# Mixer block: gated convolution, mLSTM, gated MLP, squared-ReLU feed-forward, norms

A Trainium2 kernel in Tile, and a series of changes to it. Each change is traced through the code, then its result is given.

The kernel streams weights in pieces of [128, 2048], each cut into two units; `split_unit` turns a unit into a rounded `hi` and a remainder `lo`, and `mm_t` or `mm_n` accumulate three products per block in PSUM. `advance(h)` loads and splits ahead of unit h, then runs the callbacks that `later` registered for h, so side work is placed between the matmuls of numbered units. Units 0–15 feed the convolution gate and value, 16–47 the queries and keys, 48–63 v, 64–79 the gated MLP, 80–95 the output gate and 96–127 the output projection, after which the feed-forward and the final norm run. Buffers are reused by tag: "B" holds scr, then mix, then the u tiles, and the four misc banks of PSUM rotate among the small matmuls. Recorded accesses order readers behind writers, Pool runs in code order, and a slot passes on only after every access to the tile that holds it.

## The inputs

The reference program's inputs, by name, type and shape:

~~~text
x: float32 [1, 256, 2048]
ln_mix_g: float32 [1, 2048]
w_in: float32 [1, 2048, 6152]
conv_w: float32 [1, 31, 512]
conv_b: float32 [1, 512]
conv_norm_g: float32 [1, 512]
conv_norm_b: float32 [1, 512]
qk_conv_w: float32 [1, 4, 2048]
qk_conv_b: float32 [1, 2048]
igate_b: float32 [1, 4]
fgate_b: float32 [1, 4]
mlstm_norm_g: float32 [1, 1024]
gm_norm_g: float32 [1, 512]
gm_norm_b: float32 [1, 512]
gm_w: float32 [1, 4, 128, 128]
gm_b: float32 [1, 4, 128]
w_out: float32 [1, 2048, 2048]
ln_mlp_g: float32 [1, 2048]
w_up: float32 [1, 2048, 8192]
w_down: float32 [1, 8192, 2048]
final_g: float32 [2048]
~~~

## The kernel

This version passes the check below.

~~~python
from contextlib import ExitStack
import concourse.bass as bass
import concourse.tile as tile
from concourse import mybir
from concourse.masks import make_identity
from concourse._compat import with_exitstack
F32 = mybir.dt.float32
F32R = mybir.dt.float32r
AF = mybir.ActivationFunctionType
ALU = mybir.AluOpType
PSUM = bass.MemoryType.PSUM
P = 128
T = 256
D = 2048
NK = D // P
NH = 4
DH = 256
NG = 4
CONVW = 31
QKW = 4
DFF = 8192
NQ = 4
EPS = 1e-6
RAW_BUFS, W_BUFS = 3, 5
SPLIT_AHEAD, DMA_AHEAD = 4, 10
UNITS = 2
TAIL = 4
HP = 200
ET = mybir.EngineType
IN_ORDER = [ET.Pool]
WARM = 12
UW = 2048 // UNITS
C_LNG = 0
C_CW = C_LNG + NK
C_CB = C_CW + 4 * CONVW
C_CNG = C_CB + 4
C_CNB = C_CNG + 4
C_QKW = C_CNB + 4
C_QKB = C_QKW + 16 * QKW
C_GMB = C_QKB + 16
C_LMG = C_GMB + NG
C_GB = C_LMG + NK
NCOL = C_GB + 1
R_MNG, R_GNG, R_GNB, R_FG = 0, 1024, 1536, 2048
NROW = 4096
@with_exitstack
def trunk(ctx: ExitStack, tc: tile.TileContext, x, xt, w_t, w_n, w_o, w_u, w_d, gw, gm_w, cols, rows, out):
    nc = tc.nc
    const = ctx.enter_context(tc.tile_pool(name="const", bufs=1))
    big = ctx.enter_context(tc.tile_pool(name="big", bufs=1))
    wpool = ctx.enter_context(tc.tile_pool(name="wpool", bufs=W_BUFS))
    work = ctx.enter_context(tc.tile_pool(name="work", bufs=1))
    two = ctx.enter_context(tc.tile_pool(name="two", bufs=2))
    small = ctx.enter_context(tc.tile_pool(name="small", bufs=1))
    acc = ctx.enter_context(tc.tile_pool(name="acc", bufs=2, space=PSUM))
    misc = ctx.enter_context(tc.tile_pool(name="misc", bufs=4, space=PSUM))
    ctx.enter_context(tc.manual_schedule(engines=set(IN_ORDER)))
    def mps(name):
        return misc.tile([P, 512], F32, tag="mps", name=name)
    pieces = [w_n[i] for i in range(8)]
    pieces += [w_t[i] for i in range(16)]
    pieces += [w_n[i] for i in range(8, 32)]
    pieces += [w_o[i] for i in range(16)]
    for q in range(NQ):
        pieces += [w_u[q * 16 + i] for i in range(16)]
        pieces += [w_d[q * 16 + i] for i in range(16)]
    raws, his, los = {}, {}, {}
    state = {"dma": 0, "split": 0, "later": {}}
    n_units = len(pieces) * UNITS
    def load_piece():
        j = state["dma"]
        state["dma"] += 1
        raw = wpool.tile([P, 2048], F32, tag="raw", name=f"raw{j}", bufs=RAW_BUFS)
        if j == 0:
            for i in range(4):
                if i % 2 == 0:
                    nc.sync.dma_start(xs4[:, i:i + 2, :], xt3[:, i:i + 2, :])
                nc.sync.dma_start(raw[:, i * 512:(i + 1) * 512], pieces[j][:, i * 512:(i + 1) * 512])
        elif j < 4:
            for i in range(2):
                k = 4 * j + 2 * i
                nc.sync.dma_start(xs4[:, k:k + 2, :], xt3[:, k:k + 2, :])
                nc.sync.dma_start(raw[:, i * 1024:(i + 1) * 1024], pieces[j][:, i * 1024:(i + 1) * 1024])
        else:
            nc.sync.dma_start(raw, pieces[j])
            if j == 4:
                nc.sync.dma_start(graw, gw)
                for t in range(2):
                    nc.sync.dma_start(xf[:, t], x[t * P:(t + 1) * P])
        raws[j] = raw
    def x_prep(k):
        g = colv[:, C_LNG + k:C_LNG + k + 1]
        nc.scalar.mul(xg[:, k, 0, :], xs4[:, k, :], g)
        nc.vector.scalar_tensor_tensor(out=xg[:, k, 1, :], in0=xs4[:, k, :], scalar=g,
                                       in1=xg[:, k, 0, :].bitcast(F32), op0=ALU.mult, op1=ALU.subtract)
    def split_unit():
        h = state["split"]
        state["split"] += 1
        parts = 1
        if h < 4 * UNITS:
            kn = 4 // UNITS
            for k in range(h * kn, (h + 1) * kn):
                x_prep(k)
            parts = 2 if h == 0 else 1
        raw = raws[h // UNITS][:, h % UNITS * UW:(h % UNITS + 1) * UW]
        hi = wpool.tile([P, UW], F32R, tag="hi", name=f"hi{h}")
        lo = wpool.tile([P, UW], F32R, tag="lo", name=f"lo{h}")
        n = UW // parts
        for i in range(parts):
            s = slice(i * n, (i + 1) * n)
            nc.scalar.copy(hi[:, s], raw[:, s])
            nc.vector.tensor_tensor(out=lo[:, s], in0=raw[:, s], in1=hi[:, s].bitcast(F32), op=ALU.subtract)
        his[h], los[h] = hi, lo
        if h % UNITS == UNITS - 1:
            raws.pop(h // UNITS)
    def advance(h):
        while state["dma"] * UNITS <= h + DMA_AHEAD and state["dma"] < len(pieces):
            load_piece()
        while state["split"] <= h + SPLIT_AHEAD and state["split"] < n_units:
            with tc.high_priority(HP):
                split_unit()
        for fn in state["later"].pop(h, []):
            fn()
    def later(h, fn):
        state["later"].setdefault(h, []).append(fn)
    xg = big.tile([P, NK, 2, T], F32R, tag="A", name="xg")
    scr = big.tile([P, 8192], F32, tag="B", name="scr")
    xts = scr[:, 0:4096].rearrange("p (k t) -> p k t", k=NK)
    qkT = scr[:, 0:4096].rearrange("p (k t) -> p k t", k=NK)
    colv = const.tile([P, NCOL], F32, name="colv")
    ident = const.tile([P, P], F32, name="ident")
    ones = const.tile([P, P], F32, name="ones")
    warm = const.tile([P, 8], F32, name="warm")
    nc.vector.memset(ones, 1.0)
    nc.vector.memset(warm, 1.0)
    nc.scalar.mul(warm, warm, 1.0)
    wps = mps("warm")
    for i in range(WARM):
        nc.tensor.matmul(wps[:, 0:P], lhsT=ones, rhs=ones, start=True, stop=True)
    make_identity(nc, ident)
    nhalf = const.tile([P, 8], F32, name="nhalf")
    nc.gpsimd.memset(nhalf, -0.5)
    gh = work.tile([P, NK, 100], F32R, tag="V", name="gh")
    graw = small.tile([P, NK, 8], F32, name="graw")
    nc.gpsimd.memset(gh.bitcast(F32), 0.0)
    xf = work.tile([P, 2, D], F32, tag="X", name="xf")
    nc.sync.dma_start(colv, cols)
    xt3 = xt.rearrange("p (k t) -> p k t", k=NK)
    xs4 = scr[:, 4096:8192].rearrange("p (k t) -> p k t", k=NK)
    cmask = const.tile([P, P], F32, name="cmask")
    nc.gpsimd.memset(cmask, 0.0)
    nc.gpsimd.affine_select(out=cmask, in_=cmask, pattern=[[1, P]], compare_op=ALU.is_ge, fill=1e30,
                            base=0, channel_multiplier=-1)
    selr = const.tile([36, NH, P], F32, name="selr")
    nc.gpsimd.memset(selr, 1.0)
    nc.gpsimd.affine_select(out=selr[0:32], in_=selr[0:32], pattern=[[1, NH], [0, P]], compare_op=ALU.is_equal,
                            fill=0.0, base=0, channel_multiplier=-1)
    nc.gpsimd.affine_select(out=selr[32:36], in_=selr[32:36], pattern=[[1, NH], [0, P]], compare_op=ALU.is_equal,
                            fill=0.0, base=0, channel_multiplier=-1)
    sel = const.tile([36, NH, P], F32R, name="sel")
    nc.gpsimd.tensor_copy(sel, selr)
    mr = const.tile([36, T], F32R, name="mr")
    nc.gpsimd.memset(mr.bitcast(F32), 0.0)
    wct = const.tile([P, NG, P], F32, name="wct")
    rowv = const.tile([P, 2048], F32, name="rowv")
    def rsqrt_cols(dst, src, n):
        nc.gpsimd.tensor_tensor(out=dst, in0=src, in1=nhalf[:, 0:n], op=ALU.pow)
    def diag_broadcast(dst, col2, name):
        dps = mps(name)
        for t in range(2):
            dg = two.tile([P, P], F32, tag="dg", name=f"{name}_dg{t}")
            nc.vector.tensor_scalar(out=dg, in0=ident, scalar1=col2[:, t:t + 1], scalar2=None, op0=ALU.mult)
            nc.tensor.matmul(dps[:, t * P:(t + 1) * P], lhsT=ones, rhs=dg, start=True, stop=True)
        nc.vector.tensor_copy(dst, dps[:, 0:T])
    def mm_t(pt, act, j, i):
        for h in range((j + i) * UNITS, (j + i + 1) * UNITS):
            advance(h)
            kn = NK // UNITS
            hi = his.pop(h).rearrange("p (k n) -> p k n", k=kn)
            lo = los.pop(h).rearrange("p (k n) -> p k n", k=kn)
            for kk in range(kn):
                k = h % UNITS * kn + kk
                a = dict(lhsT=hi[:, kk, :], rhs=act[:, k, :, :])
                b = dict(lhsT=lo[:, kk, :], rhs=act[:, k, 0, :])
                if k < NK - 1:
                    nc.tensor.matmul(pt[:, i, :], start=(k == 0), stop=False, **a)
                    nc.tensor.matmul(pt[:, i, 0:T], start=False, stop=False, **b)
                else:
                    nc.tensor.matmul(pt[:, i, 0:T], start=False, stop=False, **b)
                    nc.tensor.matmul(pt[:, i, :], start=False, stop=True, **a)
    def mm_n(pt, act, j, tail=0):
        kn = 4 // UNITS
        n = 4 * UNITS
        if not isinstance(pt, list):
            pt = [pt[:, 0, :], pt[:, 1, :]]
        def one(i, t, kk):
            hi = his[j * UNITS + i].rearrange("p (k n) -> p k n", k=kn)
            lo = los[j * UNITS + i].rearrange("p (k n) -> p k n", k=kn)
            k = i * kn + kk
            xh, xl = (act[:, k, s, t * P:(t + 1) * P] for s in range(2))
            nc.tensor.matmul(pt[t], lhsT=xh, rhs=hi[:, kk, :], start=(k == 0), stop=False)
            nc.tensor.matmul(pt[t], lhsT=xh, rhs=lo[:, kk, :], start=False, stop=False)
            nc.tensor.matmul(pt[t], lhsT=xl, rhs=hi[:, kk, :], start=False, stop=(k == NK - 1))
        for i in range(n - tail):
            advance(j * UNITS + i)
            for kk in range(kn):
                for t in range(2):
                    one(i, t, kk)
        if tail:
            advance(j * UNITS + n - 1)
            for t in range(2):
                for i in range(n - tail, n):
                    for kk in range(kn):
                        one(i, t, kk)
        for i in range(n):
            his.pop(j * UNITS + i)
            los.pop(j * UNITS + i)
    def acc_tile(name):
        return acc.tile([P, 2, 512], F32, tag="acc", name=name)
    sg = work.tile([P, 2, 512], F32, tag="sg", name="sg")
    pt = acc_tile("cg")
    mm_n(pt, xg, 0)
    for o_ in (0, 4):
        nc.scalar.copy(gh[:, :, o_ * 8:o_ * 8 + 4], graw[:, :, o_:o_ + 4])
        nc.vector.tensor_tensor(out=gh[:, :, 64 + o_ * 8:68 + o_ * 8], in0=graw[:, :, o_:o_ + 4],
                                in1=gh[:, :, o_ * 8:o_ * 8 + 4].bitcast(F32), op=ALU.subtract)
    gps = mps("gps")
    for k in range(NK):
        nc.tensor.matmul(gps[0:100, :], lhsT=gh[:, k, :], rhs=xg[:, k, :, :], start=(k == 0), stop=(k == NK - 1))
    rstd = const.tile([P, 2], F32, name="rstd")
    r1 = const.tile([P, T], F32, name="r1")
    ss = small.tile([P, 2], F32, name="ss")
    ss4 = small.tile([P, 2, 2], F32, name="ss4")
    for t in range(2):
        for i in range(2):
            junk = work.tile([P, D // 2], F32, tag="gv", name=f"junk{t}{i}")
            nc.scalar.activation(junk, xf[:, t, i * (D // 2):(i + 1) * (D // 2)], AF.Square,
                                 accum_out=ss4[:, t, i:i + 1])
    nc.vector.tensor_reduce(out=ss, in_=ss4, op=ALU.add, axis=mybir.AxisListType.X)
    nc.vector.tensor_scalar(out=ss, in0=ss, scalar1=1.0 / D, scalar2=EPS, op0=ALU.mult, op1=ALU.add)
    rsqrt_cols(rstd, ss, 2)
    diag_broadcast(r1, rstd, "r1ps")
    for t in range(2):
        nc.scalar.activation(sg[:, t, :], pt[:, t, :], AF.Sigmoid, scale=rstd[:, t:t + 1])
    pt = acc_tile("cv")
    mm_n(pt, xg, 4)
    for t in range(2):
        nc.vector.scalar_tensor_tensor(out=sg[:, t, :], in0=pt[:, t, :], scalar=rstd[:, t:t + 1], in1=sg[:, t, :],
                                       op0=ALU.mult, op1=ALU.mult)
    aT = work.tile([P, 4, CONVW - 1 + T], F32, tag="aT", name="aT")
    nc.gpsimd.memset(aT[:, :, 0:CONVW - 1], 0.0)
    for cp in range(2):
        ap_ = mps(f"aTp{cp}")
        for i in range(2):
            for t in range(2):
                c = 2 * cp + i
                nc.tensor.transpose(out=ap_[:, i * T + t * P:i * T + (t + 1) * P], in_=sg[:, t, c * P:(c + 1) * P],
                                    identity=ident)
        nc.scalar.copy(aT[:, 2 * cp:2 * cp + 2, CONVW - 1:], ap_.rearrange("p (c t) -> p c t", c=2))
    cvo = work.tile([P, 4, T], F32, tag="cvo", name="cvo")
    def tap(c, k):
        w = colv[:, C_CW + c * CONVW + k:C_CW + c * CONVW + k + 1]
        a, o = aT[:, c, k:k + T], cvo[:, c, :]
        if k == 0:
            nc.scalar.activation(o, a, AF.Identity, scale=w, bias=colv[:, C_CB + c:C_CB + c + 1])
        else:
            nc.vector.scalar_tensor_tensor(out=o, in0=a, scalar=w, in1=o, op0=ALU.mult, op1=ALU.add)
    for c in range(4):
        tap(c, 0)
    taps = [(c, k) for k in range(1, CONVW) for c in range(4)]
    U_QK, U_V, U_LN = 8 * UNITS, 24 * UNITS, 44 * UNITS
    for i, ck in enumerate(taps):
        later(U_QK + i if i < U_V - U_QK else U_V + (i - U_V + U_QK) * (U_LN - U_V) // (len(taps) - U_V + U_QK),
              lambda ck=ck: tap(*ck))
    gsb = scr[0:36, 6656:6912]
    gz = scr[0:36, 6912:7168]
    li = gz[0:NH, :]
    fr = scr[0:NH, 7168:7424]
    fa = gsb[0:NH]
    lf = scr[0:NH, 7424:7680]
    bb = scr[0:NH, 7680:7936]
    uu = scr[0:NH, 7936:8192]
    mm = small.tile([NH, T], F32, name="mm")
    up = gsb[0:NH, 0:P]
    er = fr
    m1 = small.tile([NH, 1], F32, name="m1")
    gcol = small.tile([P, 5, NH], F32, name="gcol")
    e0 = scr[:, 4096:5120].rearrange("p (h l) -> p h l", h=NH)
    e1 = scr[:, 5120:5632].rearrange("p (h l) -> p h l", h=NH)
    tm = scr[:, 5632:6656].rearrange("p (h l) -> p h l", h=NH)
    def gates_a():
        nc.scalar.copy(gsb, gps[64:100, 0:T])
        nc.vector.tensor_tensor(out=gz, in0=gps[0:36, T:2 * T], in1=gsb, op=ALU.add)
        nc.vector.tensor_tensor(out=gz, in0=gps[0:36, 0:T], in1=gz, op=ALU.add)
        nc.vector.tensor_tensor(out=gz, in0=gz, in1=r1[0:36, :], op=ALU.mult)
        nc.vector.tensor_scalar(out=gz, in0=gz, scalar1=colv[0:36, C_GB:C_GB + 1], scalar2=None, op0=ALU.add)
        nc.vector.tensor_copy(fr, gz[32:32 + NH, :])
        nc.scalar.activation(fa, fr, AF.Abs)
        nc.scalar.activation(fa, fa, AF.Exp, scale=-1.0)
        nc.scalar.activation(fa, fa, AF.Ln, bias=1.0)
        nc.vector.scalar_tensor_tensor(out=lf, in0=fr, scalar=0.0, in1=fa, op0=ALU.min, op1=ALU.subtract)
        for c in range(2):
            s = slice(c * P, (c + 1) * P)
            nc.vector.tensor_tensor_scan(out=bb[:, s], data0=lf[:, s], data1=lf[:, s], initial=0.0,
                                         op0=ALU.add, op1=ALU.bypass)
            nc.vector.tensor_tensor(out=uu[:, s], in0=li[:, s], in1=bb[:, s], op=ALU.subtract)
            nc.vector.tensor_tensor_scan(out=mm[:, s], data0=uu[:, s], data1=uu[:, s],
                                         initial=0.0 if c == 0 else m1, op0=ALU.max, op1=ALU.max)
            if c == 0:
                nc.vector.tensor_tensor(out=m1, in0=bb[:, P - 1:P], in1=mm[:, P - 1:P], op=ALU.add)
                nc.vector.tensor_scalar(out=up, in0=uu[:, 0:P], scalar1=bb[:, P - 1:P], scalar2=None, op0=ALU.add)
        nc.vector.tensor_tensor(out=er, in0=bb, in1=mm, op=ALU.add)
        nc.scalar.activation(er, er, AF.Exp, scale=-1.0)
    def gates_b():
        nc.scalar.copy(mr[0:NH], mm)
        nc.vector.tensor_tensor(out=mr[32:36], in0=mm, in1=mr[0:NH].bitcast(F32), op=ALU.subtract)
        gcp = mps("gcp")
        for i, src in enumerate((uu[:, 0:P], up, uu[:, P:T], er[:, 0:P], er[:, P:T])):
            nc.tensor.transpose(out=gcp[:, i * NH:(i + 1) * NH], in_=src, identity=ident[0:NH, 0:NH])
        nc.vector.tensor_copy(gcol.rearrange("p a h -> p (a h)"), gcp[:, 0:5 * NH])
    def gates_c():
        for hp in range(2):
            mb = mps(f"mb{hp}")
            for i in range(2):
                h = 2 * hp + i
                nc.tensor.matmul(mb[:, i * T:(i + 1) * T], lhsT=sel[:, h, :], rhs=mr, start=True, stop=True)
            mb3 = mb.rearrange("p (h l) -> p h l", h=2)
            hs = slice(2 * hp, 2 * hp + 2)
            for c in range(2):
                nc.vector.tensor_tensor(out=tm[:, hs, c * P:(c + 1) * P], in0=mb3[:, :, c * P:(c + 1) * P],
                                        in1=cmask.rearrange("p (o l) -> p o l", o=1).broadcast_to([P, 2, P]), op=ALU.add)
            for i in range(2):
                h = 2 * hp + i
                nc.scalar.activation(e0[:, h, P:T], mb3[:, i, P:T], AF.Exp, scale=-1.0, bias=gcol[:, 1, h:h + 1])
                nc.scalar.activation(e0[:, h, 0:P], tm[:, h, 0:P], AF.Exp, scale=-1.0, bias=gcol[:, 0, h:h + 1])
                nc.scalar.activation(e1[:, h, :], tm[:, h, P:T], AF.Exp, scale=-1.0, bias=gcol[:, 2, h:h + 1])
    for fn, h in ((gates_a, 22), (gates_b, 28), (gates_c, 32)):
        later(h, fn)
    for g in range(8):
        j = 8 + 2 * g
        pt = acc_tile(f"qk{g}")
        for i in range(2):
            mm_t(pt, xg, j, i)
        sb = two.tile([P, 2, T], F32, tag="sb", name=f"qk_sb{g}")
        nc.scalar.copy(sb, pt[:, :, T:2 * T])
        tt = two.tile([P, 2, T], F32, tag="tt", name=f"qk_t{g}")
        nc.vector.tensor_tensor(out=tt, in0=pt[:, :, 0:T], in1=sb, op=ALU.add)
        z = two.tile([P, 2, QKW - 1 + T], F32, tag="z", name=f"qk_z{g}")
        nc.gpsimd.memset(z[:, :, 0:QKW - 1], 0.0)
        for i in range(2):
            n = 2 * g + i
            nc.gpsimd.tensor_tensor(out=z[:, i, QKW - 1:], in0=tt[:, i, :], in1=r1, op=ALU.mult)
            cw = lambda k: colv[:, C_QKW + n * QKW + k:C_QKW + n * QKW + k + 1]
            ca = two.tile([P, T], F32, tag="ca", name=f"qk_c{n}")
            nc.scalar.activation(ca, z[:, i, QKW - 1:], AF.Identity, scale=cw(QKW - 1),
                                 bias=colv[:, C_QKB + n:C_QKB + n + 1])
            for k in range(QKW - 2, -1, -1):
                nc.vector.scalar_tensor_tensor(out=ca, in0=z[:, i, k:k + T], scalar=cw(k), in1=ca,
                                               op0=ALU.mult, op1=ALU.add)
            nc.scalar.activation(qkT[:, n, :], ca, AF.Silu)
        if g == 1:
            nc.sync.dma_start(wct, gm_w)
            nc.sync.dma_start(rowv, rows[0:1, 0:2048].broadcast_to([P, 2048]))
            for gi in range(NG):
                nc.gpsimd.affine_select(out=wct[:, gi, :], in_=wct[:, gi, :], pattern=[[1, P]],
                                        compare_op=ALU.is_ge, fill=0.0, base=0, channel_multiplier=-1)
    va = work.tile([P, 2, NH, DH + 2], F32, tag="V", name="va")
    nc.gpsimd.memset(va[:, :, :, DH:DH + 2], 1.0)
    for c in range(2):
        pt = acc_tile(f"v{c}")
        mm_n(pt, xg, 24 + 4 * c)
        for t in range(2):
            nc.scalar.mul(va[:, t, 2 * c:2 * c + 2, 0:DH], pt[:, t, :].rearrange("p (h e) -> p h e", h=2),
                          rstd[:, t:t + 1])
    for h in range(NH):
        sp = mps(f"sc{h}")
        for c, (lo_, hi_) in enumerate(((0, T), (P, T))):
            o = sp[:, 0:T] if c == 0 else sp[:, T:T + P]
            for dd in range(2):
                nc.tensor.matmul(o, lhsT=qkT[:, 8 + 2 * h + dd, c * P:(c + 1) * P], rhs=qkT[:, 2 * h + dd, lo_:hi_],
                                 start=(dd == 0), stop=(dd == 1))
        nc.vector.scalar_tensor_tensor(out=e0[:, h, :], in0=sp[:, 0:T], scalar=DH ** -0.5, in1=e0[:, h, :],
                                       op0=ALU.mult, op1=ALU.mult)
        nc.vector.scalar_tensor_tensor(out=e1[:, h, :], in0=sp[:, T:T + P], scalar=DH ** -0.5, in1=e1[:, h, :],
                                       op0=ALU.mult, op1=ALU.mult)
    nums = work.tile([P, 2, NH, DH + 2], F32, tag="X", name="nums")
    for t in range(2):
        for h in range(NH):
            np_ = mps(f"num{t}{h}")
            o = np_[:, 0:DH + 2]
            nc.tensor.matmul(o, lhsT=e0[:, h, t * P:(t + 1) * P], rhs=va[:, 0, h, :], start=True, stop=(t == 0))
            if t == 1:
                nc.tensor.matmul(o, lhsT=e1[:, h, :], rhs=va[:, 1, h, :], start=False, stop=True)
            nc.scalar.copy(nums[:, t, h, :], o)
    hsc = small.tile([P, 2, NH], F32, name="hsc")
    rec = small.tile([P, 2, NH], F32, name="rec")
    hss = small.tile([P, 2, NH], F32, name="hss")
    for t in range(2):
        den = nums[:, t, :, DH:DH + 1].rearrange("p h o -> p (h o)")
        nc.vector.scalar_tensor_tensor(out=hsc[:, t, :], in0=den, scalar=-1.0, in1=den, op0=ALU.mult, op1=ALU.max)
        nc.vector.tensor_tensor(out=hsc[:, t, :], in0=hsc[:, t, :], in1=gcol[:, 3 + t, :], op=ALU.max)
        nc.vector.reciprocal(rec[:, t, :], hsc[:, t, :])
        for h in range(NH):
            junk2 = two.tile([P, DH], F32, tag="ca", name=f"hj{t}{h}")
            nc.scalar.activation(junk2, nums[:, t, h, 0:DH], AF.Square, scale=rec[:, t, h:h + 1],
                                 accum_out=hss[:, t, h:h + 1])
    hss2 = hss.rearrange("p t h -> p (t h)")
    nc.vector.tensor_scalar(out=hss2, in0=hss2, scalar1=1.0 / DH, scalar2=EPS, op0=ALU.mult, op1=ALU.add)
    rsqrt_cols(hsc.rearrange("p t h -> p (t h)"), hss2, 8)
    nc.vector.tensor_tensor(out=hsc, in0=hsc, in1=rec, op=ALU.mult)
    def to_mix(dst, k0, pst):
        p3 = pst.rearrange("p (k t) -> p k t", k=2)
        nc.scalar.copy(dst[:, k0:k0 + 2, 0, :], p3)
        nc.vector.tensor_tensor(out=dst[:, k0:k0 + 2, 1, :], in0=p3, in1=dst[:, k0:k0 + 2, 0, :].bitcast(F32),
                                op=ALU.subtract)
    mix = big.tile([P, NK, 2, T], F32R, tag="B", name="mix")
    gv = work.tile([P, 2, 512], F32, tag="gv", name="gv")
    pt = acc_tile("gvp")
    mm_n(pt, xg, 32)
    mv = small.tile([P, 2, 2], F32, name="mv")
    st = small.tile([P, 2, 6], F32, name="st")
    gr = small.tile([P, 2], F32, name="gr")
    gr2 = small.tile([P, 2], F32, name="gr2")
    for t in range(2):
        nc.scalar.activation(gv[:, t, :], pt[:, t, :], AF.Gelu_apprx_tanh, scale=rstd[:, t:t + 1])
        nc.vector.bn_stats(out=st[:, t, :], in_=gv[:, t, :])
        nc.vector.bn_aggr(out=mv[:, t, :], in_=st[:, t, :])
        nc.vector.tensor_scalar(out=gr[:, t:t + 1], in0=mv[:, t, 1:2], scalar1=EPS, scalar2=None, op0=ALU.add)
    rsqrt_cols(gr2, gr, 2)
    h0 = 36 * UNITS
    spp = [mps(f"spp{t}") for t in range(2)]
    for t in range(2):
        nc.vector.tensor_scalar(out=gv[:, t, :], in0=gv[:, t, :], scalar1=mv[:, t, 0:1], scalar2=gr2[:, t:t + 1],
                                op0=ALU.subtract, op1=ALU.mult)
        nc.gpsimd.tensor_tensor(out=gv[:, t, :], in0=gv[:, t, :], in1=rowv[:, R_GNG:R_GNG + 512], op=ALU.mult)
        nc.gpsimd.tensor_tensor(out=gv[:, t, :], in0=gv[:, t, :], in1=rowv[:, R_GNB:R_GNB + 512], op=ALU.add)
        later(h0 + 4 + 2 * t, lambda t=t: [
            nc.tensor.matmul(spp[t][:, g * P:(g + 1) * P], lhsT=wct[:, g, :], rhs=gv[:, t, g * P:(g + 1) * P],
                             start=True, stop=True) for g in range(NG)])
    gu = work.tile([P, 2, 512], F32, tag="gv", name="gu")
    pt = acc_tile("gup")
    mm_n(pt, xg, 36)
    for t in range(2):
        nc.scalar.activation(gu[:, t, :], pt[:, t, :], AF.Gelu_apprx_tanh, scale=rstd[:, t:t + 1])
        for g in range(NG):
            gs = slice(g * P, (g + 1) * P)
            nc.vector.scalar_tensor_tensor(out=gu[:, t, gs], in0=spp[t][:, gs],
                                           scalar=colv[:, C_GMB + g:C_GMB + g + 1], in1=gu[:, t, gs],
                                           op0=ALU.add, op1=ALU.mult)
    def c_out(gp):
        cps = mps(f"cT{gp}")
        for i in range(2):
            for t in range(2):
                g = 2 * gp + i
                nc.tensor.transpose(out=cps[:, i * T + t * P:i * T + (t + 1) * P], in_=gu[:, t, g * P:(g + 1) * P],
                                    identity=ident)
        to_mix(mix, 2 * gp, cps)
    for gp in range(2):
        later(40 * UNITS + 3 + gp, lambda gp=gp: c_out(gp))
    st_ln = {}
    def ln_a():
        csum = two.tile([P, T], F32, tag="ca", name="csum")
        nc.gpsimd.tensor_tensor(out=csum, in0=cvo[:, 0, :], in1=cvo[:, 1, :], op=ALU.add)
        for c in (2, 3):
            nc.gpsimd.tensor_tensor(out=csum, in0=csum, in1=cvo[:, c, :], op=ALU.add)
        st_ln["m"] = mps_ = mps("lnm")
        nc.tensor.matmul(mps_[:, 0:T], lhsT=ones, rhs=csum, start=True, stop=True)
    def ln_a2():
        mps_ = st_ln["m"]
        for c in range(4):
            nc.vector.scalar_tensor_tensor(out=cvo[:, c, :], in0=mps_[:, 0:T], scalar=-1.0 / 512, in1=cvo[:, c, :],
                                           op0=ALU.mult, op1=ALU.add)
        st_ln["sq"] = sq = work.tile([P, 4, T], F32, tag="sg", name="sq")
        nc.scalar.activation(sq, cvo, AF.Square)
    def ln_b():
        sq = st_ln["sq"]
        vps = mps("lnv")
        for t in range(2):
            for c in range(4):
                nc.tensor.matmul(vps[:, t:t + 1], lhsT=sq[:, c, t * P:(t + 1) * P], rhs=ones[:, 0:1],
                                 start=(c == 0), stop=(c == 3))
        lnr = small.tile([P, 2], F32, name="lnr")
        nc.vector.tensor_scalar(out=lnr, in0=vps[:, 0:2], scalar1=1.0 / 512, scalar2=EPS, op0=ALU.mult, op1=ALU.add)
        st_ln["lnc"] = lnc = small.tile([P, 2], F32, name="lnc")
        rsqrt_cols(lnc, lnr, 2)
    def ln_c():
        lnb = two.tile([P, T], F32, tag="lnb", bufs=1, name="lnb")
        diag_broadcast(lnb, st_ln["lnc"], "lnps")
        for c in range(4):
            nc.vector.tensor_tensor(out=cvo[:, c, :], in0=cvo[:, c, :], in1=lnb, op=ALU.mult)
            ay = two.tile([P, T], F32, tag="ca", name=f"ay{c}")
            nc.scalar.activation(ay, cvo[:, c, :], AF.Silu, scale=colv[:, C_CNG + c:C_CNG + c + 1],
                                 bias=colv[:, C_CNB + c:C_CNB + c + 1])
            nc.scalar.copy(mix[:, 8 + c, 0, :], ay)
            nc.vector.tensor_tensor(out=mix[:, 8 + c, 1, :], in0=ay, in1=mix[:, 8 + c, 0, :].bitcast(F32), op=ALU.subtract)
    for i, fn in enumerate((ln_a, ln_a2, ln_b, ln_c)):
        later(U_LN + 1 + 3 * i, fn)
    og = work.tile([P, 2, NH, DH], F32, tag="V", name="og")
    for c in range(2):
        pt = acc_tile(f"o{c}")
        mm_n(pt, xg, 40 + 4 * c)
        for t in range(2):
            hs = slice(2 * c, 2 * c + 2)
            nc.scalar.activation(og[:, t, hs, :], pt[:, t, :].rearrange("p (h e) -> p h e", h=2), AF.Sigmoid,
                                 scale=rstd[:, t:t + 1])
            nc.gpsimd.tensor_tensor(out=og[:, t, hs, :].rearrange("p h e -> p (h e)"),
                                    in0=og[:, t, hs, :].rearrange("p h e -> p (h e)"),
                                    in1=rowv[:, R_MNG + c * 512:R_MNG + (c + 1) * 512], op=ALU.mult)
            for h in range(2 * c, 2 * c + 2):
                nc.vector.scalar_tensor_tensor(out=og[:, t, h, :], in0=nums[:, t, h, 0:DH],
                                               scalar=hsc[:, t, h:h + 1], in1=og[:, t, h, :],
                                               op0=ALU.mult, op1=ALU.mult)
        def hb_out(h):
            hp_ = mps(f"hbT{h}")
            for e in range(2):
                for t in range(2):
                    nc.tensor.transpose(out=hp_[:, e * T + t * P:e * T + (t + 1) * P],
                                        in_=og[:, t, h, e * P:(e + 1) * P], identity=ident)
            to_mix(mix, (4, 6, 12, 14)[h], hp_)
        for h in range(2):
            later((44 + 4 * c) * UNITS + 4 + h, lambda h=2 * c + h: hb_out(h))
    xr = work.tile([P, 2, D], F32, tag="X", name="xr")
    for t in range(2):
        nc.sync.dma_start(xr[:, t], x[t * P:(t + 1) * P])
    x2 = big.tile([P, NK, 2, T], F32R, tag="A", name="x2")
    st2 = small.tile([P, 2, 4], F32, name="st2")
    jb = 48
    for c in range(4):
        pt = acc_tile(f"wo{c}")
        mm_n(pt, mix, jb + 4 * c)
        cs = slice(c * 512, (c + 1) * 512)
        for t in range(2):
            nc.vector.tensor_tensor(out=xr[:, t, cs], in0=pt[:, t, :], in1=xr[:, t, cs], op=ALU.add)
            jk = two.tile([P, 512], F32, tag="z", name=f"jk{c}{t}")
            nc.scalar.activation(jk, xr[:, t, cs], AF.Square, accum_out=st2[:, t, c:c + 1])
        for cp in range(2):
            tps = mps(f"x2T{c}{cp}")
            for i in range(2):
                for t in range(2):
                    o = c * 512 + (2 * cp + i) * P
                    nc.tensor.transpose(out=tps[:, i * T + t * P:i * T + (t + 1) * P], in_=xr[:, t, o:o + P],
                                        identity=ident)
            for i in range(2):
                k = 4 * c + 2 * cp + i
                g = colv[:, C_LMG + k:C_LMG + k + 1]
                nc.scalar.mul(x2[:, k, 0, :], tps[:, i * T:(i + 1) * T], g)
                nc.vector.scalar_tensor_tensor(out=x2[:, k, 1, :], in0=tps[:, i * T:(i + 1) * T], scalar=g,
                                               in1=x2[:, k, 0, :].bitcast(F32), op0=ALU.mult, op1=ALU.subtract)
    r2 = const.tile([P, 2], F32, name="r2")
    nc.vector.tensor_reduce(out=r2, in_=st2, op=ALU.add, axis=mybir.AxisListType.X)
    nc.vector.tensor_scalar(out=r2, in0=r2, scalar1=1.0 / D, scalar2=EPS, op0=ALU.mult, op1=ALU.add)
    nc.vector.reciprocal(r2, r2)
    fgv = work.tile([P, D], F32, tag="V", name="fgv")
    nc.sync.dma_start(fgv, rows[0:1, R_FG:R_FG + D].broadcast_to([P, D]))
    st3 = small.tile([P, 2, 4], F32, name="st3")
    ssf = small.tile([P, 2], F32, name="ssf")
    rf = small.tile([P, 2], F32, name="rf")
    for q in range(NQ):
        jb = 64 + q * 32
        u = big.tile([P, NK, 2, T], F32R, tag="B", name=f"u{q}")
        for g in range(8):
            j = jb + 2 * g
            pt = acc_tile(f"up{q}{g}")
            for i in range(2):
                mm_t(pt, x2, j, i)
            sb = two.tile([P, 2, T], F32, tag="sb", name=f"u_sb{q}{g}")
            nc.scalar.copy(sb, pt[:, :, T:2 * T])
            tt = two.tile([P, 2, T], F32, tag="tt", name=f"u_t{q}{g}")
            nc.vector.tensor_tensor(out=tt, in0=pt[:, :, 0:T], in1=sb, op=ALU.add)
            nc.vector.scalar_tensor_tensor(out=tt, in0=tt, scalar=0.0, in1=tt, op0=ALU.max, op1=ALU.mult)
            nc.scalar.copy(u[:, 2 * g:2 * g + 2, 0, :], tt)
            nc.vector.tensor_tensor(out=u[:, 2 * g:2 * g + 2, 1, :], in0=tt,
                                    in1=u[:, 2 * g:2 * g + 2, 0, :].bitcast(F32), op=ALU.subtract)
        for c in range(4):
            last = q == NQ - 1
            j = jb + 16 + 4 * c
            if last and c == 3:
                pt = [mps("dl0"), mps("dl1")]
                mm_n(pt, u, j, tail=TAIL)
            else:
                pt = acc_tile(f"dn{q}{c}")
                pt = [pt[:, 0, :], pt[:, 1, :]]
                mm_n(pt, u, j)
            cs = slice(c * 512, (c + 1) * 512)
            for t in range(2):
                nc.vector.scalar_tensor_tensor(out=xr[:, t, cs], in0=pt[t], scalar=r2[:, t:t + 1],
                                               in1=xr[:, t, cs], op0=ALU.mult, op1=ALU.add)
                if last:
                    jk = two.tile([P, 512], F32, tag="z", name=f"jf{c}{t}")
                    nc.scalar.activation(jk, xr[:, t, cs], AF.Square, accum_out=st3[:, t, c:c + 1])
                    if c < 3:
                        nc.gpsimd.tensor_tensor(out=xr[:, t, cs], in0=xr[:, t, cs], in1=fgv[:, cs], op=ALU.mult)
                    if c == 2:
                        nc.vector.tensor_reduce(out=ssf[:, t:t + 1], in_=st3[:, t, 0:3], op=ALU.add,
                                                axis=mybir.AxisListType.X)
                        nc.vector.tensor_scalar(out=ssf[:, t:t + 1], in0=ssf[:, t:t + 1], scalar1=1.0 / D,
                                                scalar2=EPS, op0=ALU.mult, op1=ALU.add)
                    if c == 3:
                        rt = rf[:, t:t + 1]
                        nc.vector.tensor_scalar(out=rt, in0=st3[:, t, 3:4], scalar1=1.0 / D,
                                                scalar2=ssf[:, t:t + 1], op0=ALU.mult, op1=ALU.add)
                        rsqrt_cols(rt, rt, 1)
                        nc.vector.tensor_scalar(out=xr[:, t, 0:512], in0=xr[:, t, 0:512], scalar1=rt, scalar2=None,
                                                op0=ALU.mult)
                        nc.sync.dma_start(out[t * P:(t + 1) * P, 0:512], xr[:, t, 0:512])
                        nc.scalar.mul(xr[:, t, 512:1280], xr[:, t, 512:1280], rt)
                        nc.gpsimd.tensor_scalar(out=xr[:, t, 1280:1536], in0=xr[:, t, 1280:1536], scalar1=rt,
                                                scalar2=None, op0=ALU.mult)
                        nc.vector.scalar_tensor_tensor(out=xr[:, t, cs], in0=xr[:, t, cs], scalar=rt,
                                                       in1=fgv[:, cs], op0=ALU.mult, op1=ALU.mult)
                        nc.sync.dma_start(out[t * P:(t + 1) * P, 512:2048], xr[:, t, 512:2048])
def _layout(i):
    import numpy as np
    c = lambda a: np.ascontiguousarray(a)
    a = {k: np.asarray(v) for k, v in i.items()}
    w_in = a["w_in"][0]
    x = a["x"][0]
    CC, MC = 512, 1024
    o_cv, o_cg, o_q, o_k = 0, CC, 2 * CC, 2 * CC + MC
    o_v, o_o = o_k + MC, o_k + 2 * MC
    o_ig = o_o + MC
    o_gu = o_ig + 8
    o_gv = o_gu + 512
    def t_pieces(w):
        n = w.shape[1] // P
        return c(w.reshape(NK, P, n, P).transpose(2, 1, 0, 3).reshape(n, P, NK * P))
    def n_pieces(w):
        nch = w.shape[1] // 512
        ng = w.shape[0] // 512
        return w.reshape(ng, 4, P, nch, 512).transpose(3, 0, 2, 1, 4).reshape(nch * ng, P, 2048)
    cut = lambda o, n: w_in[:, o:o + n]
    w_t = t_pieces(cut(o_q, 2 * MC))
    w_n = c(np.concatenate([n_pieces(cut(o, n)) for o, n in
                            ((o_cg, CC), (o_cv, CC), (o_v, MC), (o_gv, 512), (o_gu, 512), (o_o, MC))]))
    wo = a["w_out"][0]
    w_o = c(n_pieces(np.concatenate([wo[1536:2048], wo[512:1024], wo[0:512], wo[1024:1536]])))
    w_u = t_pieces(a["w_up"][0])
    wd = a["w_down"][0]
    w_d = c(np.concatenate([n_pieces(wd[q * 2048:(q + 1) * 2048]) for q in range(NQ)]))
    gw = c(w_in[:, o_ig:o_ig + 8].reshape(NK, P, 8).transpose(1, 0, 2))
    xt = c(x.T.reshape(NK, P, T).transpose(1, 0, 2).reshape(P, NK * T))
    def cv(v):
        return v.reshape(-1, P).T
    gb = np.zeros((P, 1), np.float32)
    gb[0:4, 0] = a["igate_b"][0]
    gb[32:36, 0] = a["fgate_b"][0]
    cw = a["conv_w"][0].reshape(CONVW, 4, P).transpose(2, 1, 0).reshape(P, -1)
    qkw = a["qk_conv_w"][0].reshape(QKW, 16, P).transpose(2, 1, 0).reshape(P, -1)
    cols = c(np.concatenate([cv(a["ln_mix_g"][0]), cw, cv(a["conv_b"][0]), cv(a["conv_norm_g"][0]),
                             cv(a["conv_norm_b"][0]), qkw, cv(a["qk_conv_b"][0]), a["gm_b"][0].T,
                             cv(a["ln_mlp_g"][0]), gb], axis=1))
    rows = c(np.concatenate([a["mlstm_norm_g"][0], a["gm_norm_g"][0], a["gm_norm_b"][0], a["final_g"]])[None])
    gm_w = c(a["gm_w"][0].transpose(2, 0, 1))
    return dict(x=c(x), xt=xt, w_t=w_t, w_n=w_n, w_o=w_o, w_u=w_u, w_d=w_d, gw=gw, gm_w=gm_w, cols=cols, rows=rows)
def kernel(**inputs):
    import concourse.bacc as _bacc
    import concourse.tile as _tile
    from concourse.bass_utils import run_bass_kernel_spmd as _run
    nc = _bacc.Bacc("TRN2", target_bir_lowering=False, num_devices=1)
    arrays, args = {}, {}
    for name, a in _layout(inputs).items():
        arrays[f"in_{name}"] = a
        args[name] = nc.dram_tensor(f"in_{name}", a.shape, mybir.dt.from_np(a.dtype), kind="ExternalInput").ap()
    args["out"] = nc.dram_tensor("out_0", (T, D), F32, kind="ExternalOutput").ap()
    with _tile.TileContext(nc) as tc:
        trunk(tc, **args)
    r = _run(nc, [arrays], core_ids=[0])
    return r.results[0]["out_0"].reshape(1, T, D)
~~~

## The check

Each version is built for the chip and then run in the instruction-level simulator with its race detector on. The run must end, and the outputs must be finite and agree with the reference within bounds. A version can fail by a data race (a PSUM bank conflict among them), a semaphore race, a deadlock, NaN or inf, wrong values, a read of memory that it has not written, or a refusal by the build. The simulator fills memory that was never written with NaN and refuses most reads of bytes that still belong to an earlier tile. Tile gives a tile its slot at its first write; tiles of one tag take their slots in the order in which the code first writes them, while other ready work may be reordered; a deadlock over slots is found when the kernel is built.

## Change 1, to the kernel above

~~~diff
--- before.py
+++ after.py
@@ -463,6 +463,9 @@
         nc.gpsimd.tensor_tensor(out=csum, in0=cvo[:, 0, :], in1=cvo[:, 1, :], op=ALU.add)
         for c in (2, 3):
             nc.gpsimd.tensor_tensor(out=csum, in0=csum, in1=cvo[:, c, :], op=ALU.add)
+        st_ln["s"] = csum
+    def ln_a1():
+        csum = st_ln["s"]
         st_ln["m"] = mps_ = mps("lnm")
         nc.tensor.matmul(mps_[:, 0:T], lhsT=ones, rhs=csum, start=True, stop=True)
     def ln_a2():
@@ -484,7 +487,7 @@
         st_ln["lnc"] = lnc = small.tile([P, 2], F32, name="lnc")
         rsqrt_cols(lnc, lnr, 2)
     def ln_c():
-        lnb = two.tile([P, T], F32, tag="lnb", bufs=1, name="lnb")
+        lnb = two.tile([P, T], F32, tag="lns", bufs=1, name="lnb")
         diag_broadcast(lnb, st_ln["lnc"], "lnps")
         for c in range(4):
             nc.vector.tensor_tensor(out=cvo[:, c, :], in0=cvo[:, c, :], in1=lnb, op=ALU.mult)
@@ -493,8 +496,8 @@
                                  bias=colv[:, C_CNB + c:C_CNB + c + 1])
             nc.scalar.copy(mix[:, 8 + c, 0, :], ay)
             nc.vector.tensor_tensor(out=mix[:, 8 + c, 1, :], in0=ay, in1=mix[:, 8 + c, 0, :].bitcast(F32), op=ALU.subtract)
-    for i, fn in enumerate((ln_a, ln_a2, ln_b, ln_c)):
-        later(U_LN + 1 + 3 * i, fn)
+    for i, fn in enumerate((ln_a, ln_a1, ln_a2, ln_b, ln_c)):
+        later(U_LN + 1 + 2 * i, fn)
     og = work.tile([P, 2, NH, DH], F32, tag="V", name="og")
     for c in range(2):
         pt = acc_tile(f"o{c}")
~~~

The change splits the matmul of csum out of ln_a into a new ln_a1, spaces the five layer-norm steps two units apart instead of three, and renames lnb's tag to "lns". Two things are to be checked: whether csum keeps its "ca" slot intact from ln_a until the matmul in ln_a1 has read it, and whether ln_c writes mix[:, 8:12] before the first wo matmuls read those rows.

U_LN is 44 * 2 = 88, so `later(U_LN + 1 + 2 * i, fn)` puts the five steps at units 89, 91, 93, 95 and 97. `ln_a` fills csum at 89 with three gpsimd adds, and the matmul with `rhs=csum` is issued at 91. The other "ca" tiles are the qk_c and hj tiles, all first written before unit 64, and ay0 to ay3 in `ln_c` at 97. None is first written between 89 and 91, and a slot passes on only after all accesses to its tile, that matmul included. csum therefore reaches the matmul whole. Tag "lns" has lnb as its only tile.

`mm_n(pt, mix, jb + 4 * c)` with jb = 48 starts at unit 96, and each unit takes kn = 2 rows after its own `advance`. Rows 8 and 9 are read at unit 100, rows 10 and 11 at 101. `ln_c` writes these four rows at 97, three units earlier in the code, so the reads are ordered behind the writes. Rows 12 to 15 come from `hb_out` at 100 and 101 and are read at 102 and 103.

Verdict: it passes the check.

Result: the version passed the check.

## Change 2, on top of change 1

~~~diff
--- before.py
+++ after.py
@@ -437,6 +437,12 @@
         later(h0 + 4 + 2 * t, lambda t=t: [
             nc.tensor.matmul(spp[t][:, g * P:(g + 1) * P], lhsT=wct[:, g, :], rhs=gv[:, t, g * P:(g + 1) * P],
                              start=True, stop=True) for g in range(NG)])
+    mix = big.tile([P, NK, 2, T], F32R, tag="B", name="mix")
+    def to_mix(dst, k0, pst):
+        p3 = pst.rearrange("p (k t) -> p k t", k=2)
+        nc.scalar.copy(dst[:, k0:k0 + 2, 0, :], p3)
+        nc.vector.tensor_tensor(out=dst[:, k0:k0 + 2, 1, :], in0=p3, in1=dst[:, k0:k0 + 2, 0, :].bitcast(F32),
+                                op=ALU.subtract)
     gu = work.tile([P, 2, 512], F32, tag="gv", name="gu")
     pt = acc_tile("gup")
     mm_n(pt, xg, 36)
@@ -459,7 +465,7 @@
         later(40 * UNITS + 3 + gp, lambda gp=gp: c_out(gp))
     st_ln = {}
     def ln_a():
-        csum = two.tile([P, T], F32, tag="ca", name="csum")
+        csum = two.tile([P, T], F32, tag="lns", bufs=1, name="csum")
         nc.gpsimd.tensor_tensor(out=csum, in0=cvo[:, 0, :], in1=cvo[:, 1, :], op=ALU.add)
         for c in (2, 3):
             nc.gpsimd.tensor_tensor(out=csum, in0=csum, in1=cvo[:, c, :], op=ALU.add)
@@ -475,13 +481,14 @@
                                            op0=ALU.mult, op1=ALU.add)
         st_ln["sq"] = sq = work.tile([P, 4, T], F32, tag="sg", name="sq")
         nc.scalar.activation(sq, cvo, AF.Square)
+        nc.gpsimd.tensor_tensor(out=sq[:, 0:2, :], in0=sq[:, 0:2, :], in1=sq[:, 2:4, :], op=ALU.add)
+        nc.gpsimd.tensor_tensor(out=sq[:, 0, :], in0=sq[:, 0, :], in1=sq[:, 1, :], op=ALU.add)
     def ln_b():
         sq = st_ln["sq"]
         vps = mps("lnv")
         for t in range(2):
-            for c in range(4):
-                nc.tensor.matmul(vps[:, t:t + 1], lhsT=sq[:, c, t * P:(t + 1) * P], rhs=ones[:, 0:1],
-                                 start=(c == 0), stop=(c == 3))
+            nc.tensor.matmul(vps[:, t:t + 1], lhsT=sq[:, 0, t * P:(t + 1) * P], rhs=ones[:, 0:1],
+                             start=True, stop=True)
         lnr = small.tile([P, 2], F32, name="lnr")
         nc.vector.tensor_scalar(out=lnr, in0=vps[:, 0:2], scalar1=1.0 / 512, scalar2=EPS, op0=ALU.mult, op1=ALU.add)
         st_ln["lnc"] = lnc = small.tile([P, 2], F32, name="lnc")
~~~

The change adds a second mix and to_mix below the spp callbacks, puts csum in lnb's one-buffer "lns" tag, and folds sq's four chunks on gpsimd so that ln_b needs one matmul per t. Two things are to be checked: whether csum's last reader precedes lnb's first write in the shared slot, and whether sq[:, 0, :] holds the sum of all four squared chunks when ln_b reads it.

csum is filled by three gpsimd adds at unit 89, and its last reader is the lnm matmul of `ln_a1` at 91. lnb, the only other tile of "lns", is first written in `ln_c` at 97 by the `tensor_copy` of `diag_broadcast`. That copy descends from lnm through `ln_a2`, `ln_b` and lnc, and csum's readers need nothing from lnb. One slot of 1024 bytes serves both in turn without a circle.

Square writes chunks s0 to s3 of sq. The first gpsimd add leaves s0+s2 and s1+s3 in chunks 0 and 1, and the second leaves s0+s1+s2+s3 in chunk 0. `ln_b` at 95 reads only `sq[:, 0, ...]`, once per t, so vps holds each square once. The two vps columns share a bank, and the Trainium skill's page "PSUM — Partial Sum Buffer" states that a starting matmul clears status bits and not data, so column 0 survives.

The earlier mix tile is never written and takes no slot. `c_out`, `ln_c`, `hb_out` and the wo matmuls all use the rebound name.

Verdict: it passes the check.

Result: the version passed the check.

## Change 3, on top of change 2

~~~diff
--- before.py
+++ after.py
@@ -239,7 +239,7 @@
     nc.vector.tensor_reduce(out=ss, in_=ss4, op=ALU.add, axis=mybir.AxisListType.X)
     nc.vector.tensor_scalar(out=ss, in0=ss, scalar1=1.0 / D, scalar2=EPS, op0=ALU.mult, op1=ALU.add)
     rsqrt_cols(rstd, ss, 2)
-    diag_broadcast(r1, rstd, "r1ps")
+    later(12, lambda: diag_broadcast(r1, rstd, "r1ps"))
     for t in range(2):
         nc.scalar.activation(sg[:, t, :], pt[:, t, :], AF.Sigmoid, scale=rstd[:, t:t + 1])
     pt = acc_tile("cv")
@@ -249,14 +249,6 @@
                                        op0=ALU.mult, op1=ALU.mult)
     aT = work.tile([P, 4, CONVW - 1 + T], F32, tag="aT", name="aT")
     nc.gpsimd.memset(aT[:, :, 0:CONVW - 1], 0.0)
-    for cp in range(2):
-        ap_ = mps(f"aTp{cp}")
-        for i in range(2):
-            for t in range(2):
-                c = 2 * cp + i
-                nc.tensor.transpose(out=ap_[:, i * T + t * P:i * T + (t + 1) * P], in_=sg[:, t, c * P:(c + 1) * P],
-                                    identity=ident)
-        nc.scalar.copy(aT[:, 2 * cp:2 * cp + 2, CONVW - 1:], ap_.rearrange("p (c t) -> p c t", c=2))
     cvo = work.tile([P, 4, T], F32, tag="cvo", name="cvo")
     def tap(c, k):
         w = colv[:, C_CW + c * CONVW + k:C_CW + c * CONVW + k + 1]
@@ -265,10 +257,20 @@
             nc.scalar.activation(o, a, AF.Identity, scale=w, bias=colv[:, C_CB + c:C_CB + c + 1])
         else:
             nc.vector.scalar_tensor_tensor(out=o, in0=a, scalar=w, in1=o, op0=ALU.mult, op1=ALU.add)
-    for c in range(4):
-        tap(c, 0)
+    def conv_in():
+        for cp in range(2):
+            ap_ = mps(f"aTp{cp}")
+            for i in range(2):
+                for t in range(2):
+                    c = 2 * cp + i
+                    nc.tensor.transpose(out=ap_[:, i * T + t * P:i * T + (t + 1) * P], in_=sg[:, t, c * P:(c + 1) * P],
+                                        identity=ident)
+            nc.scalar.copy(aT[:, 2 * cp:2 * cp + 2, CONVW - 1:], ap_.rearrange("p (c t) -> p c t", c=2))
+        for c in range(4):
+            tap(c, 0)
     taps = [(c, k) for k in range(1, CONVW) for c in range(4)]
-    U_QK, U_V, U_LN = 8 * UNITS, 24 * UNITS, 44 * UNITS
+    U_QK, U_V, U_LN = 8 * UNITS + 4, 24 * UNITS, 44 * UNITS
+    later(U_QK - 3, conv_in)
     for i, ck in enumerate(taps):
         later(U_QK + i if i < U_V - U_QK else U_V + (i - U_V + U_QK) * (U_LN - U_V) // (len(taps) - U_V + U_QK),
               lambda ck=ck: tap(*ck))
@@ -384,36 +386,34 @@
         nc.vector.scalar_tensor_tensor(out=e1[:, h, :], in0=sp[:, T:T + P], scalar=DH ** -0.5, in1=e1[:, h, :],
                                        op0=ALU.mult, op1=ALU.mult)
     nums = work.tile([P, 2, NH, DH + 2], F32, tag="X", name="nums")
-    for t in range(2):
-        for h in range(NH):
-            np_ = mps(f"num{t}{h}")
-            o = np_[:, 0:DH + 2]
-            nc.tensor.matmul(o, lhsT=e0[:, h, t * P:(t + 1) * P], rhs=va[:, 0, h, :], start=True, stop=(t == 0))
-            if t == 1:
-                nc.tensor.matmul(o, lhsT=e1[:, h, :], rhs=va[:, 1, h, :], start=False, stop=True)
-            nc.scalar.copy(nums[:, t, h, :], o)
     hsc = small.tile([P, 2, NH], F32, name="hsc")
     rec = small.tile([P, 2, NH], F32, name="rec")
     hss = small.tile([P, 2, NH], F32, name="hss")
-    for t in range(2):
-        den = nums[:, t, :, DH:DH + 1].rearrange("p h o -> p (h o)")
-        nc.vector.scalar_tensor_tensor(out=hsc[:, t, :], in0=den, scalar=-1.0, in1=den, op0=ALU.mult, op1=ALU.max)
-        nc.vector.tensor_tensor(out=hsc[:, t, :], in0=hsc[:, t, :], in1=gcol[:, 3 + t, :], op=ALU.max)
-        nc.vector.reciprocal(rec[:, t, :], hsc[:, t, :])
-        for h in range(NH):
-            junk2 = two.tile([P, DH], F32, tag="ca", name=f"hj{t}{h}")
-            nc.scalar.activation(junk2, nums[:, t, h, 0:DH], AF.Square, scale=rec[:, t, h:h + 1],
-                                 accum_out=hss[:, t, h:h + 1])
-    hss2 = hss.rearrange("p t h -> p (t h)")
-    nc.vector.tensor_scalar(out=hss2, in0=hss2, scalar1=1.0 / DH, scalar2=EPS, op0=ALU.mult, op1=ALU.add)
-    rsqrt_cols(hsc.rearrange("p t h -> p (t h)"), hss2, 8)
-    nc.vector.tensor_tensor(out=hsc, in0=hsc, in1=rec, op=ALU.mult)
-    def to_mix(dst, k0, pst):
-        p3 = pst.rearrange("p (k t) -> p k t", k=2)
-        nc.scalar.copy(dst[:, k0:k0 + 2, 0, :], p3)
-        nc.vector.tensor_tensor(out=dst[:, k0:k0 + 2, 1, :], in0=p3, in1=dst[:, k0:k0 + 2, 0, :].bitcast(F32),
-                                op=ALU.subtract)
-    mix = big.tile([P, NK, 2, T], F32R, tag="B", name="mix")
+    def nums_out():
+        for t in range(2):
+            for h in range(NH):
+                np_ = mps(f"num{t}{h}")
+                o = np_[:, 0:DH + 2]
+                nc.tensor.matmul(o, lhsT=e0[:, h, t * P:(t + 1) * P], rhs=va[:, 0, h, :], start=True, stop=(t == 0))
+                if t == 1:
+                    nc.tensor.matmul(o, lhsT=e1[:, h, :], rhs=va[:, 1, h, :], start=False, stop=True)
+                nc.scalar.copy(nums[:, t, h, :], o)
+    def nums_norm():
+        for t in range(2):
+            den = nums[:, t, :, DH:DH + 1].rearrange("p h o -> p (h o)")
+            nc.vector.scalar_tensor_tensor(out=hsc[:, t, :], in0=den, scalar=-1.0, in1=den, op0=ALU.mult, op1=ALU.max)
+            nc.vector.tensor_tensor(out=hsc[:, t, :], in0=hsc[:, t, :], in1=gcol[:, 3 + t, :], op=ALU.max)
+            nc.vector.reciprocal(rec[:, t, :], hsc[:, t, :])
+            for h in range(NH):
+                junk2 = two.tile([P, DH], F32, tag="ca", name=f"hj{t}{h}")
+                nc.scalar.activation(junk2, nums[:, t, h, 0:DH], AF.Square, scale=rec[:, t, h:h + 1],
+                                     accum_out=hss[:, t, h:h + 1])
+        hss2 = hss.rearrange("p t h -> p (t h)")
+        nc.vector.tensor_scalar(out=hss2, in0=hss2, scalar1=1.0 / DH, scalar2=EPS, op0=ALU.mult, op1=ALU.add)
+        rsqrt_cols(hsc.rearrange("p t h -> p (t h)"), hss2, 8)
+        nc.vector.tensor_tensor(out=hsc, in0=hsc, in1=rec, op=ALU.mult)
+    later(32 * UNITS + 2, nums_out)
+    later(32 * UNITS + 4, nums_norm)
     gv = work.tile([P, 2, 512], F32, tag="gv", name="gv")
     pt = acc_tile("gvp")
     mm_n(pt, xg, 32)
~~~

The change defers the r1 broadcast to unit 12, the aT transposes and first taps to conv_in, and the nums work to nums_out and nums_norm, leaving one mix definition. Two things are to be checked: whether r1 is written before gates_a and the qk loop's gpsimd multiply read it, and whether scr's e0 and e1 are read by nums_out before mix takes tag "B".

`later(12, ...)` is registered ahead of `mm_n(pt, xg, 4)`, whose units are 8 to 15, so the callback runs in that group. rstd has already been finished by `rsqrt_cols(rstd, ss, 2)`, and `diag_broadcast` writes r1 with its `tensor_copy`. `gates_a` reads `r1[0:36, :]` at unit 22. The first gpsimd multiply by r1 stands after the two `mm_t` calls of g = 0, which cover units 16 to 19. Both readers come after unit 12 in the code and are ordered behind the copy.

e0 and e1 are views of scr, which holds the one slot of "B". `gates_c` fills them at 32, the sc loop scales them after unit 63, and `nums_out` reads them at 66. mix is first written by `to_mix` in `c_out(0)` at 40 * 2 + 3 = 83 and waits there for scr's accesses to end; `nums_out` needs nothing from mix. va stays in "V" until og is written after unit 87.

`conv_in` at 17 precedes the first later tap at 20, and `nums_norm` at 68 precedes the og loop's reads of hsc.

Verdict: it passes the check.

Result: the version passed the check.

## Change 4, on top of change 2

~~~diff
--- before.py
+++ after.py
@@ -239,7 +239,7 @@
     nc.vector.tensor_reduce(out=ss, in_=ss4, op=ALU.add, axis=mybir.AxisListType.X)
     nc.vector.tensor_scalar(out=ss, in0=ss, scalar1=1.0 / D, scalar2=EPS, op0=ALU.mult, op1=ALU.add)
     rsqrt_cols(rstd, ss, 2)
-    diag_broadcast(r1, rstd, "r1ps")
+    later(12, lambda: diag_broadcast(r1, rstd, "r1ps"))
     for t in range(2):
         nc.scalar.activation(sg[:, t, :], pt[:, t, :], AF.Sigmoid, scale=rstd[:, t:t + 1])
     pt = acc_tile("cv")
@@ -265,10 +265,20 @@
             nc.scalar.activation(o, a, AF.Identity, scale=w, bias=colv[:, C_CB + c:C_CB + c + 1])
         else:
             nc.vector.scalar_tensor_tensor(out=o, in0=a, scalar=w, in1=o, op0=ALU.mult, op1=ALU.add)
-    for c in range(4):
-        tap(c, 0)
+    def conv_in():
+        for cp in range(2):
+            ap_ = mps(f"aTp{cp}")
+            for i in range(2):
+                for t in range(2):
+                    c = 2 * cp + i
+                    nc.tensor.transpose(out=ap_[:, i * T + t * P:i * T + (t + 1) * P], in_=sg[:, t, c * P:(c + 1) * P],
+                                        identity=ident)
+            nc.scalar.copy(aT[:, 2 * cp:2 * cp + 2, CONVW - 1:], ap_.rearrange("p (c t) -> p c t", c=2))
+        for c in range(4):
+            tap(c, 0)
     taps = [(c, k) for k in range(1, CONVW) for c in range(4)]
-    U_QK, U_V, U_LN = 8 * UNITS, 24 * UNITS, 44 * UNITS
+    U_QK, U_V, U_LN = 8 * UNITS + 4, 24 * UNITS, 44 * UNITS
+    later(U_QK - 3, conv_in)
     for i, ck in enumerate(taps):
         later(U_QK + i if i < U_V - U_QK else U_V + (i - U_V + U_QK) * (U_LN - U_V) // (len(taps) - U_V + U_QK),
               lambda ck=ck: tap(*ck))
@@ -384,36 +394,34 @@
         nc.vector.scalar_tensor_tensor(out=e1[:, h, :], in0=sp[:, T:T + P], scalar=DH ** -0.5, in1=e1[:, h, :],
                                        op0=ALU.mult, op1=ALU.mult)
     nums = work.tile([P, 2, NH, DH + 2], F32, tag="X", name="nums")
-    for t in range(2):
-        for h in range(NH):
-            np_ = mps(f"num{t}{h}")
-            o = np_[:, 0:DH + 2]
-            nc.tensor.matmul(o, lhsT=e0[:, h, t * P:(t + 1) * P], rhs=va[:, 0, h, :], start=True, stop=(t == 0))
-            if t == 1:
-                nc.tensor.matmul(o, lhsT=e1[:, h, :], rhs=va[:, 1, h, :], start=False, stop=True)
-            nc.scalar.copy(nums[:, t, h, :], o)
     hsc = small.tile([P, 2, NH], F32, name="hsc")
     rec = small.tile([P, 2, NH], F32, name="rec")
     hss = small.tile([P, 2, NH], F32, name="hss")
-    for t in range(2):
-        den = nums[:, t, :, DH:DH + 1].rearrange("p h o -> p (h o)")
-        nc.vector.scalar_tensor_tensor(out=hsc[:, t, :], in0=den, scalar=-1.0, in1=den, op0=ALU.mult, op1=ALU.max)
-        nc.vector.tensor_tensor(out=hsc[:, t, :], in0=hsc[:, t, :], in1=gcol[:, 3 + t, :], op=ALU.max)
-        nc.vector.reciprocal(rec[:, t, :], hsc[:, t, :])
-        for h in range(NH):
-            junk2 = two.tile([P, DH], F32, tag="ca", name=f"hj{t}{h}")
-            nc.scalar.activation(junk2, nums[:, t, h, 0:DH], AF.Square, scale=rec[:, t, h:h + 1],
-                                 accum_out=hss[:, t, h:h + 1])
-    hss2 = hss.rearrange("p t h -> p (t h)")
-    nc.vector.tensor_scalar(out=hss2, in0=hss2, scalar1=1.0 / DH, scalar2=EPS, op0=ALU.mult, op1=ALU.add)
-    rsqrt_cols(hsc.rearrange("p t h -> p (t h)"), hss2, 8)
-    nc.vector.tensor_tensor(out=hsc, in0=hsc, in1=rec, op=ALU.mult)
-    def to_mix(dst, k0, pst):
-        p3 = pst.rearrange("p (k t) -> p k t", k=2)
-        nc.scalar.copy(dst[:, k0:k0 + 2, 0, :], p3)
-        nc.vector.tensor_tensor(out=dst[:, k0:k0 + 2, 1, :], in0=p3, in1=dst[:, k0:k0 + 2, 0, :].bitcast(F32),
-                                op=ALU.subtract)
-    mix = big.tile([P, NK, 2, T], F32R, tag="B", name="mix")
+    def nums_out():
+        for t in range(2):
+            for h in range(NH):
+                np_ = mps(f"num{t}{h}")
+                o = np_[:, 0:DH + 2]
+                nc.tensor.matmul(o, lhsT=e0[:, h, t * P:(t + 1) * P], rhs=va[:, 0, h, :], start=True, stop=(t == 0))
+                if t == 1:
+                    nc.tensor.matmul(o, lhsT=e1[:, h, :], rhs=va[:, 1, h, :], start=False, stop=True)
+                nc.scalar.copy(nums[:, t, h, :], o)
+    def nums_norm():
+        for t in range(2):
+            den = nums[:, t, :, DH:DH + 1].rearrange("p h o -> p (h o)")
+            nc.vector.scalar_tensor_tensor(out=hsc[:, t, :], in0=den, scalar=-1.0, in1=den, op0=ALU.mult, op1=ALU.max)
+            nc.vector.tensor_tensor(out=hsc[:, t, :], in0=hsc[:, t, :], in1=gcol[:, 3 + t, :], op=ALU.max)
+            nc.vector.reciprocal(rec[:, t, :], hsc[:, t, :])
+            for h in range(NH):
+                junk2 = two.tile([P, DH], F32, tag="ca", name=f"hj{t}{h}")
+                nc.scalar.activation(junk2, nums[:, t, h, 0:DH], AF.Square, scale=rec[:, t, h:h + 1],
+                                     accum_out=hss[:, t, h:h + 1])
+        hss2 = hss.rearrange("p t h -> p (t h)")
+        nc.vector.tensor_scalar(out=hss2, in0=hss2, scalar1=1.0 / DH, scalar2=EPS, op0=ALU.mult, op1=ALU.add)
+        rsqrt_cols(hsc.rearrange("p t h -> p (t h)"), hss2, 8)
+        nc.vector.tensor_tensor(out=hsc, in0=hsc, in1=rec, op=ALU.mult)
+    later(32 * UNITS + 2, nums_out)
+    later(32 * UNITS + 4, nums_norm)
     gv = work.tile([P, 2, 512], F32, tag="gv", name="gv")
     pt = acc_tile("gvp")
     mm_n(pt, xg, 32)
~~~

The change defers the r1 broadcast, adds conv_in with transposes, aT copies and first taps beside the existing inline transposes, and defers the nums work to nums_out and nums_norm. Two things are to be checked: whether sg and aT hold the right values through both sets of aTp{cp} copies and every tap, and whether the misc slots suffice for both sets while gps awaits gates_a.

The inline loop transposes sg after unit 15 and copies it into columns 30 to 285 of aT. `conv_in` at unit 17 transposes the same sg, whose slot passes only to sq at 93, and copies the same numbers to the same columns. Columns 0 to 29 keep the memset's zeros. `tap(c, 0)` now stands only in `conv_in`, after its copies, so each chunk of cvo is started once. The other 120 taps run at units 20 to 87 and read an aT that no longer changes.

misc has four slots. gps keeps one from its matmuls until `gates_a` at 22. warm ends with its 12 matmuls, and r1ps, written at 12, ends with the copy into r1. Each of the four aTp tiles ends with its own `nc.scalar.copy`, which waits for that tile's four transposes and, in `conv_in`, for the inline copy to the same columns. Three slots therefore circulate without gps. `gates_a` uses gps, r1 and colv and nothing that `conv_in` makes, so even a wait for gps's slot closes no circle. r1 at 12 precedes its readers after 19 and at 22.

Verdict: it passes the check.

Result: the version passed the check.

## Change 5, to the kernel above

~~~diff
--- before.py
+++ after.py
@@ -459,7 +459,7 @@
         later(40 * UNITS + 3 + gp, lambda gp=gp: c_out(gp))
     st_ln = {}
     def ln_a():
-        csum = two.tile([P, T], F32, tag="ca", name="csum")
+        csum = two.tile([P, T], F32, tag="lns", bufs=1, name="csum")
         nc.gpsimd.tensor_tensor(out=csum, in0=cvo[:, 0, :], in1=cvo[:, 1, :], op=ALU.add)
         for c in (2, 3):
             nc.gpsimd.tensor_tensor(out=csum, in0=csum, in1=cvo[:, c, :], op=ALU.add)
~~~

The change moves csum in ln_a from the two-buffer "ca" tag to a new one-buffer tag "lns" in the pool two, while lnb keeps its own tag. Two things are to be checked: whether the added "lns" slot still fits in SBUF beside all other pools, and whether csum's single slot holds the complete sum of cvo's four chunks until the lnm matmul has read it.

Per partition, with each slot rounded up to 32 bytes, big takes 65,536 bytes and wpool 3 * 8192 + 10 * 4096 = 65,536. const takes 19,072, work 41,504, two 16,448 and small 2,176, a total of 210,272. The "lns" slot is 256 * 4 = 1,024 bytes with `bufs=1`, which gives 211,296. The Trainium skill's page "SBUF — State Buffer" leaves about 208 KiB usable, so the slot fits with about 1,500 to spare.

csum is the only tile of "lns", because lnb still has its own tag; nothing else is ever written to that slot. The last tap, i = 119, lands at 48 + 87 * 40 // 88 = 87, so cvo is complete before `ln_a` at 89. Three gpsimd adds in code order form chunks 0+1, then +2, then +3, and the lnm matmul with `rhs=csum` stands behind them. `ln_a2` rewrites cvo only at 92, ordered behind those reads. `ln_c` stays at 98, ahead of the wo reads of rows 8 to 11 at 100 and 101.

Verdict: it passes the check.

Result: the version passed the check.

## Change 6, to the kernel above

~~~diff
--- before.py
+++ after.py
@@ -472,6 +472,8 @@
                                            op0=ALU.mult, op1=ALU.add)
         st_ln["sq"] = sq = work.tile([P, 4, T], F32, tag="sg", name="sq")
         nc.scalar.activation(sq, cvo, AF.Square)
+        nc.gpsimd.tensor_tensor(out=sq[:, 0:2, :], in0=sq[:, 0:2, :], in1=sq[:, 2:4, :], op=ALU.add)
+        nc.gpsimd.tensor_tensor(out=sq[:, 0, :], in0=sq[:, 0, :], in1=sq[:, 1, :], op=ALU.add)
     def ln_b():
         sq = st_ln["sq"]
         vps = mps("lnv")
~~~

The change adds two gpsimd additions after the Square in ln_a2 that add sq's chunks together in place, writing sq[:, 0:2, :] and then sq[:, 0, :]. Two things are to be checked: whether the additions run after Square has written sq and before ln_b's matmuls read it, and whether those matmuls count each of the four squared chunks exactly once in vps.

`ln_a2` runs at unit 92. Square writes the four chunks of sq, call them s0 to s3, and the two gpsimd adds stand behind it in the code and read what it wrote. `ln_b` runs at 95, and its matmuls read sq after the adds have written it. The order holds at this place.

The first add leaves s0+s2 in chunk 0 and s1+s3 in chunk 1. The second makes chunk 0 equal to s0+s1+s2+s3. Chunk 1 still holds s1+s3, and chunks 2 and 3 still hold s2 and s3. `for c in range(4):` in `ln_b` is unchanged and accumulates all four chunks into `vps[:, t:t + 1]`, so the column gets s0 + 2 s1 + 2 s2 + 3 s3.

That is eight chunk sums where four belong, while `scalar1=1.0 / 512` still divides by one set. For chunks of equal power the variance doubles, and lnb falls to 0.71 of its value. `ln_c` scales cvo by it before Silu, so rows 8 to 11 of mix, the wo product and the output are wrong.

Verdict: it gives wrong values.

Result: the version gave wrong values.

~~~text
output 0 (1, 256, 2048): relative error 1.216e-01 (under 2e-2 is asked for); farthest at (0, 29, 1971): 16.883508682250977 for 10.415393829345703
~~~
